# A change to a kernel

A Trainium2 kernel in Tile. Each change is traced through the code before it is run; then its result is given, and at the end why.

## The inputs

From the reference program:

~~~python
D_MODEL = 1024
BATCH = 1
SEQ = 1024
DEPTH = 1
H_R = 8
N_R = 64
C_R = H_R * N_R
DECAY_LORA = 64
AAA_LORA = 64
GATE_LORA = 128
RW_SIZES = (C_R, C_R, C_R, DECAY_LORA, AAA_LORA, GATE_LORA)
RW_COLS = sum(RW_SIZES)
LNX_EPS = 64e-5
H_M = 4
DK_M = 64
DV_M = 128
C_MQK = H_M * DK_M
C_MV = H_M * DV_M
ML_SIZES = (C_MQK, C_MQK, C_MV, C_MV, H_M, H_M)
ML_COLS = sum(ML_SIZES)
QK_CONV = 4
CHUNK = 64
GATE_CAP = 15.0
N_IN = RW_COLS + ML_COLS
D_MIX = C_R + C_MV
D_FF = 2816
FFN_CONV = 3
NORM_EPS = 1e-6
_first_inputs = first_inputs
_narrow_inputs = first_inputs
D_RNN = 1024
RNN_BLOCKS = 8
RNN_BLOCK_W = D_RNN // RNN_BLOCKS
CONV_W = 4
LRU_C = 8.0
N_HEADS = 8
QK_NOPE = 128
QK_ROPE = 64
QK_DIM = QK_NOPE + QK_ROPE
V_DIM = 128
Q_LORA = 256
KV_LORA = 256
ROPE_THETA = 10000.0
Q_BLOCK = 128
N_GROUPS = 8
EXPERTS_PER_GROUP = 8
N_EXPERTS = N_GROUPS * EXPERTS_PER_GROUP
TOP_K = 2
D_EXPERT = 256
MOE_BLOCK = 128
EPS = 1e-6
_drawn_inputs = setup_inputs
def setup_inputs(seed=0):
    out = dict(first_inputs(seed))
    for name, value in second_inputs(seed + 1).items():
        if name != "x":
            out[name + "_2"] = value
    return out
def setup_inputs(seed=0):
    import zlib
    import numpy as np
    out = dict(_drawn_inputs(seed))
    spreads = {}
    factors = {'conv_b_2': 7.234,
     'lru_ba_2': 64.0,
     'lru_bx_2': 64.0,
     'q_norm_g_2': 8.0,
     'kv_norm_g_2': 8.0,
     'qk_norm_q_g_2': 8.0,
     'qk_norm_k_g_2': 8.0,
     'router_bg_2': 64.0,
     'router_be_2': 64.0,
     'lru_wa_2': 4.461,
     'norm2_g_2': 4.715}
    for name, (base, spread) in spreads.items():
        noise = np.random.default_rng([zlib.crc32(name.encode()), seed]).standard_normal(out[name].shape)
        drawn = base * np.exp(spread * noise) if base else spread * noise
        out[name] = __import__('jax').numpy.asarray(drawn.astype(out[name].dtype))
    for name, factor in factors.items():
        out[name] = (out[name] * factor).astype(out[name].dtype)
    return out
~~~

## The kernel

This version passes the check below. Parts that the changes do not touch are left out, as marked.

~~~python
import numpy as np
from contextlib import ExitStack, contextmanager
import concourse.bass as bass
import concourse.tile as tile
import concourse.bacc as bacc
from concourse import mybir
F32 = mybir.dt.float32
F32R = mybir.dt.float32r
I32 = mybir.dt.int32
BF16 = mybir.dt.bfloat16
AF = mybir.ActivationFunctionType
OP = mybir.AluOpType
# ... lines 13 to 19 left out
EPS = 1e-6
# ... lines 21 to 29 left out
def _cols(*parts):
    out, at = [], 0
    for name, a in parts:
# ... lines 33 to 36 left out
        out.append(c)
# ... lines 38 to 44 left out
def _const(group, **arrays):
    out, at = [], 0
    for name, a in arrays.items():
# ... lines 48 to 51 left out
        out.append(a)
# ... lines 53 to 78 left out
        before=(np.arange(128)[None, :] > p),
# ... lines 80 to 89 left out
def layout(inp):
# ... lines 91 to 99 left out
    params.append(("router_b", np.concatenate([rb, np.zeros(56, rb.dtype)])))
    gq, gk = f["qk_norm_q_g_2"][0], f["qk_norm_k_g_2"][0]
    for n, g in (("q", gq), ("k", gk)):
        params.append(("gn" + n, g[:128]))
        params.append(("gr" + n, np.concatenate([g[128:160], g[160:192], g[160:192], g[128:160]])))
# ... lines 105 to 151 left out
class Bg:
    def __init__(self, gen):
        self.gen, self.live = gen, True
    def step(self):
        if not self.live:
            return None
        try:
            return next(self.gen)
# ... lines 160 to 166 left out
class Stream:
    def __init__(self, kern, pool, act, tag="w", kt=4, lag=2, bufs=3):
        self.k, self.pool, self.act, self.tag, self.kt, self.lag, self.bufs = kern, pool, act, tag, kt, lag, bufs
        self.jobs, self.tiles = [], []
# ... lines 171 to 175 left out
    def add(self, src, halves, evac, act=None):
        kc, m = src.shape[1], src.shape[2]
        first = len(self.tiles)
        for k in range(0, kc, self.kt):
            self.tiles.append((src[:, k:min(kc, k + self.kt)], min(kc, k + self.kt) - k, m))
        self.jobs.append((first, len(self.tiles) - first, m, halves, evac, act or self.act))
# ... lines 182 to 190 left out
    def split(self):
# ... lines 192 to 195 left out
        _, n, m = self.tiles[i]
# ... lines 197 to 202 left out
    def run(self):
        nc = self.k.nc
        j = 0
        while j < len(self.jobs):
            first, nt, m, halves, evac, (ah, al) = self.jobs[j]
            for hi, hf in enumerate(halves):
                ps = self.k.pg.tile([128, 512], F32, name="g", tag="g")
                n, total = 0, 3 * sum(self.tiles[first + t][1] for t in range(nt))
                for t in range(nt):
# ... lines 212 to 226 left out
                    if hi == len(halves) - 1:
                        del self.hl[first + t]
                        self.late.append([1, lambda: self.nsplit < len(self.tiles) and self.split()])
                self.late.append([self.lag, lambda e=evac, h=hf, p=ps, d=j + (hi == len(halves) - 1): (
# ... lines 231 to 235 left out
    def later(self, steps, fn):
        self.late.append([steps, fn])
    def step(self):
        try:
            return next(self.gen)
        except StopIteration:
            return None
    def until(self, job):
        while self.done < job and self.step() is not None:
            pass
class Kern:
    def __init__(self, nc, tc, I, ctx):
        self.nc, self.tc, self.I = nc, tc, I
# ... lines 249 to 253 left out
        for name, bufs in pools:
# ... lines 255 to 269 left out
        group, at, n = CST[name]
        return self.cst[group][:, at:at + n]
    def P(self, name, c=None):
        at, n = PCOLS[name]
        return self.pcol[:, at:at + n] if c is None else self.pcol[:, at + c:at + c + 1]
    def rsqrt(self, pool, y, t, tag="rs"):
        nc = self.nc
        u = pool.tile(list(t.shape), F32, name=tag + "u", tag=tag + "u")
        nc.vector.tensor_scalar(y.bitcast(I32), t.bitcast(I32), -0.5, 1597463007.0, op0=OP.mult, op1=OP.add)
        for _ in range(3):
            nc.vector.tensor_tensor(u, y, y, op=OP.mult)
            nc.vector.scalar_tensor_tensor(u, u, -0.5, t, op0=OP.mult, op1=OP.mult)
            nc.vector.scalar_tensor_tensor(y, u, 1.5, y, op0=OP.add, op1=OP.mult)
# ... lines 283 to 286 left out
    def norm_T(self, src, gname, HT, LT, pool, halves=(0, 1), pre=None, rows=None):
        nc = self.nc
        for half in halves:
            ss = pool.tile([128, 4], F32, name="ss")
            r = pool.tile([128, 4], F32, name="rr")
            xs = []
            for i in range(4):
# ... lines 294 to 296 left out
                nc.scalar.activation(junk, src[half * 4 + i], AF.Square, accum_out=ss[:, i:i + 1])
            nc.vector.tensor_scalar(ss, ss, 1.0 / D, EPS, op0=OP.mult, op1=OP.add)
            self.rsqrt(pool, r, ss)
            for i in range(4):
                x = pool.tile([128, D], F32, name="xs", bufs=4)
                nc.vector.tensor_scalar(x, src[half * 4 + i], r[:, i:i + 1], None, op0=OP.mult)
                xs.append(x)
                if rows is not None:
                    rows(half * 4 + i, x)
            for c in range(KC):
                ps = self.pm.tile([128, 4, 128], F32, name="tp", tag="m")
# ... lines 308 to 315 left out
    def weave(self, fg, bg, budget):
        wait = {id(g): 0 for g in fg}
        live = list(fg)
        owed = 0.0
        rounds = 0
        while live:
            rounds += 1
            for g in list(live):
                if wait[id(g)] > 0:
                    wait[id(g)] -= 1
                    continue
                try:
                    wait[id(g)] = (next(g) or 1) - 1
                except StopIteration:
                    live.remove(g)
            owed = min(owed, 0.0) + budget
            while bg is not None and owed > 0:
                t = bg.step()
                if t is None:
                    break
                owed -= t
        return rounds
    @staticmethod
    def drain(g):
        while True:
            try:
                next(g)
# ... lines 343 to 354 left out
    def headsum(self, src):
        nc = self.nc
        ps = self.pm.tile([128, 4, 2], F32, name="hs", tag="m")
# ... lines 358 to 360 left out
    def headbc(self, col):
# ... lines 362 to 365 left out
        ps = self.pm.tile([128, 4, 128], F32, name="hb", tag="m")
# ... lines 367 to 369 left out
    def rwkv_setup(self, ctx):
# ... lines 371 to 384 left out
        rp = self.rp = ctx.enter_context(tc.tile_pool(name="rwk", bufs=1))
# ... lines 386 to 399 left out
    def rwkv_s1(self, p, hf, rkv, U):
        nc, pm, rp = self.nc, self.pm, self.rp
        r, k, v = rkv
# ... lines 403 to 410 left out
        zps = pm.tile([128, 512], F32, name="z", tag="m")
# ... lines 412 to 417 left out
        aps = pm.tile([128, 512], F32, name="a", tag="m")
# ... lines 419 to 424 left out
        ss = rp.tile([128, 4, 2], F32, name="kss", bufs=1)
        nc.vector.tensor_scalar(ss, hs, 1e-24, None, op0=OP.max)
# ... lines 427 to 434 left out
        nc.gpsimd.tensor_tensor(rn, ss, self.mhalf.rearrange("p (a b) -> p a b", a=4), op=OP.pow)
# ... lines 436 to 475 left out
        ps = pm.tile([128, 8, 64], F32, name="vt", tag="m")
# ... lines 477 to 483 left out
        for g in range(2):
            cs = slice(4 * g, 4 * g + 4)
            ps = pm.tile([128, 4, 128], F32, name="bt", tag="m")
# ... lines 487 to 495 left out
        for g in range(2):
            cs = slice(4 * g, 4 * g + 4)
            gp = [pm.tile([128, 4, 128], F32, name=f"G{h}", tag="m") for h in range(2)]
# ... lines 499 to 528 left out
    def rwkv_inverse(self, A, AB, U):
        nc, pm, rp = self.nc, self.pm, self.rp
# ... lines 531 to 551 left out
        for g in range(8 // n):
# ... lines 553 to 558 left out
            def mm(lhs, rhs, nm):
                ps = pm.tile([128, n, 128], F32, name=nm, tag="m")
# ... lines 561 to 578 left out
    def rwkv_s2(self, p, hf, U, S):
        nc, pm, pc_, rp = self.nc, self.pm, self.pc, self.rp
# ... lines 581 to 615 left out
        y = W("y", tag="po")
# ... lines 617 to 621 left out
        sq = W("sq2", tag="po")
# ... lines 623 to 627 left out
        ss = rp.tile([128, 4, 2], F32, name="yss", bufs=1)
        rn = rp.tile([128, 4, 2], F32, name="yrn", bufs=1)
        nc.vector.tensor_scalar(ss, hs, 1.0 / 64, LNX_EPS, op0=OP.mult, op1=OP.add)
        nc.gpsimd.tensor_tensor(rn, ss, self.mhalf.rearrange("p (a b) -> p a b", a=4), op=OP.pow)
# ... lines 632 to 637 left out
        out = W("yo", tag="po")
# ... lines 639 to 656 left out
    def mlstm(self, mp, pmT, start, chunk):
        nc, pm, pc = self.nc, self.pm, self.pc
# ... lines 659 to 664 left out
        ps = pm.tile([128, 8, 64], F32, name="gt", tag="m")
# ... lines 666 to 669 left out
        for dst, at, j in ((ig, 0, 0), (z, 32, 4)):
# ... lines 671 to 681 left out
        for nm, src in (("lf", lf), ("ig", ig)):
            rows[nm] = rpool.tile([4, 1024], F32, name=nm + "r")
            for hf in range(2):
                ps = pm.tile([4, 4, 128], F32, name="gr", tag="m")
# ... lines 686 to 724 left out
        for nm, src in (("ib", ib), ("ws", wsa), ("em", m)):
            ps = pm.tile([128, 8, 4], F32, name="gc", tag="m")
# ... lines 727 to 736 left out
        big = bctx.enter_context(self.tc.tile_pool(name="mbig", bufs=1))
        qk = []
        for i in range(2):
# ... lines 740 to 742 left out
            qk.append(raw)
        qT, qS, kT = [], [], []
        cw = big.tile([128, 20], F32, name="cw")
        at = PCOLS["qk_conv_w"][0]
# ... lines 747 to 751 left out
        for i in range(4):
            f = 0.0625 if i < 2 else 0.5
            raw = qk[i]
            if i + 2 < 4:
# ... lines 756 to 758 left out
                qk.append(nx)
# ... lines 760 to 771 left out
            if i < 2:
                y = big.tile([128, 1024], F32, name=f"qs{i}")
                nc.gpsimd.tensor_tensor(y, x, SCb[:, i], op=OP.mult)
                qT.append(x)
                qS.append(y)
            else:
                kT.append(x)
# ... lines 779 to 789 left out
        nxt = fetch(0)
# ... lines 791 to 793 left out
        for c in range(8):
            tk = slice(c * 128, (c + 1) * 128)
            R1b, vraw, so = nxt
            if c < 7:
                nxt = fetch(c + 1)
            ps = pm.tile([128, 4, 128], F32, name="vt", tag="m")
# ... lines 800 to 823 left out
            if c < 7:
                ps = pm.tile([128, 2, 128], F32, name="kt", tag="m")
# ... lines 826 to 830 left out
            nd = [pc.tile([128, 2, 129], F32, name="nd", tag="ch", bufs=2) for _ in range(2)]
# ... lines 832 to 837 left out
            if c < 7:
                cp = pm.tile([128, 2, 129], F32, name="cs", tag="m")
# ... lines 840 to 849 left out
            ss = big.tile([128, 4], F32, name="mss", bufs=2)
# ... lines 851 to 858 left out
            for h in range(4):
                nc.scalar.activation(junk, nd[h % 2][:, h // 2, 0:128], AF.Square, scale=rec[:, h:h + 1],
                                     accum_out=ss[:, h:h + 1])
            nc.vector.tensor_scalar(ss, ss, 1.0 / 128, EPS, op0=OP.mult, op1=OP.add)
            self.rsqrt(big, rs, ss, "mrs")
# ... lines 864 to 872 left out
            ps = pm.tile([128, 4, 128], F32, name="ht", tag="m")
# ... lines 874 to 897 left out
    def load_T(self, pool, src, tag, bufs, rbufs=2):
# ... lines 899 to 904 left out
    def block1(self):
        nc, tc, I = self.nc, self.tc, self.I
# ... lines 907 to 909 left out
        with ExitStack() as c1:
# ... lines 911 to 913 left out
            with tc.tile_pool(name="nm", bufs=2) as nm:
                xt = []
                def pre(i):
                    x = nm.tile([128, 1024], F32, name="x", bufs=4)
                    nc.sync.dma_start(x, I["x"][i * 128:(i + 1) * 128])
                    xt.append(x)
# ... lines 920 to 926 left out
        with tc.tile_pool(name="wo", bufs=1) as wo, tc.tile_pool(name="mp", bufs=1) as mp:
            todo = []
            bg = Bg(self.w_out(wo, x1, todo))
            self.weave([self.mlstm(mp, pmT, bg.until, lambda *a: todo.append(a))], bg, 0.8)
            bg.until(True)
        self.ffn(x1)
        with tc.tile_pool(name="fin", bufs=2) as fp:
# ... lines 934 to 936 left out
            ss = fp.tile([128, 8], F32, name="ss", bufs=1)
            r = fp.tile([128, 8], F32, name="rr", bufs=1)
            for i in range(8):
                junk = fp.tile([128, 1024], F32, name="junk", bufs=1)
                nc.scalar.activation(junk, x1[i], AF.Square, accum_out=ss[:, i:i + 1])
            nc.vector.tensor_scalar(ss, ss, 1.0 / D, EPS, op0=OP.mult, op1=OP.add)
            self.rsqrt(fp, r, ss)
            for i in range(8):
                nc.vector.scalar_tensor_tensor(x1[i], x1[i], r[:, i:i + 1], g, op0=OP.mult, op1=OP.mult)
    def rwkv_all(self, ctx, st, wk, pmT):
        nc, I = self.nc, self.I
# ... lines 948 to 957 left out
        rkv = {}
        def rw_jobs(u):
            p, hf = units[u]
            for i, nm in enumerate("krv"):
                def ev(hf, ps, nm=nm):
                    t = rkv[u, nm] = rp.tile([128, 512], F32, name=nm + "T", bufs=2)
# ... lines 964 to 985 left out
        for t in range(9):
            fg = []
            if t > 0:
                fg.append(self.rwkv_s2(*units[t - 1], U.pop(t - 1), S[units[t - 1][0]]))
            if t < 8:
                U[t] = {}
                fg.append(self.rwkv_s1(*units[t], [rkv.pop((t, n)) for n in "rkv"], U[t]))
            self.weave(fg, st, 0.7)
# ... lines 994 to 996 left out
    def w_out(self, wo, x1, todo):
        nc, I = self.nc, self.I
        pend = []
        def add(tt, hf, p):
# ... lines 1001 to 1003 left out
            pend.append(lambda: nc.vector.tensor_tensor(xs, xs, p, op=OP.add))
# ... lines 1005 to 1013 left out
        for k in range(4):
# ... lines 1015 to 1018 left out
            ps.append((yh, yl) + W(k))
# ... lines 1020 to 1035 left out
    def ffn(self, x1):
        nc, tc, I = self.nc, self.tc, self.I
        with ExitStack() as c1:
            HT, LT = self.act_tiles()
            wk = c1.enter_context(tc.tile_pool(name="wk2", bufs=2))
            with tc.tile_pool(name="nm2", bufs=2) as nm:
# ... lines 1042 to 1072 left out
            for j in range(NJ):
                st.add(I["w_ffn_up"][j], (0, 1), ev_a(j))
                jobs.append(st.add(I["w_ffn_up"][NJ + j], (0, 1), ev_b(j)))
            for g in range(NJ // G):
                js = range(g * G, g * G + G)
                wd = []
                for j in js:
                    wd.append(self.load_T(fk, I["w_ffn_down"][j], "wd", G))
# ... lines 1081 to 1094 left out
    def colsum(self, ps, sq, parts, start, stop, at=0):
# ... lines 1096 to 1098 left out
    def block2(self):
        nc, tc, I = self.nc, self.tc, self.I
# ... lines 1101 to 1106 left out
        with ExitStack() as cp:
            self.psum(cp, ("pg", 3), ("pm", 5))
# ... lines 1109 to 1111 left out
            with tc.tile_pool(name="nm3", bufs=2) as nm:
# ... lines 1113 to 1118 left out
    def branches(self, act):
        nc, tc, I = self.nc, self.tc, self.I
        with ExitStack() as c1:
# ... lines 1122 to 1176 left out
            def gate(n, g, q, xh, xl, out):
                wh, wl = hs["w", n]
                ps = self.pm.tile([128, 512], F32, name="gps", tag="m")
# ... lines 1180 to 1184 left out
                a, s = W("la", 1, "xl"), th[0]
                nc.scalar.activation(a, th[0], AF.Exp, scale=col(0, n), bias=col(0, n))
                nc.scalar.activation(s, th[0], AF.Tanh, scale=col(1, n), bias=col(1, n))
                nc.scalar.activation(s, s, AF.Sqrt, scale=0.25)
                nc.vector.scalar_tensor_tensor(x, th[1], 1.0, x, op0=OP.add, op1=OP.mult)
                nc.vector.scalar_tensor_tensor(s, a, 1.0, s, op0=OP.add, op1=OP.mult)
                nc.vector.tensor_tensor(x, x, s, op=OP.mult)
                h = W("lh")
                nc.vector.tensor_tensor_scan(h, a, x, 0.0, op0=OP.mult, op1=OP.add)
                hs[n] = h
            def ev_y(n):
                def ev(hf, ps):
                    if hf == 0:
                        hs["y", n] = W("yy"), W("ty", 1, "xh")
                    cs = slice(hf * 512, hf * 512 + 512)
                    y, t = (z[:, cs] for z in hs["y", n])
                    nc.scalar.activation(y, ps, AF.Copy)
                    nc.scalar.activation(t, ps, AF.Square)
                    nc.gpsimd.tensor_scalar(t, t, 0.044715, 1.0, op0=OP.mult, op1=OP.add)
                    nc.gpsimd.tensor_tensor(t, t, y, op=OP.mult)
                    if hf == 1:
                        st.later(6, lambda: gelu(n))
                return ev
            def gelu(n):
                y, t = hs["y", n]
                nc.scalar.activation(t, t, AF.Tanh, scale=GELU_C)
                nc.vector.scalar_tensor_tensor(y, t, 1.0, y, op0=OP.add, op1=OP.mult)
                nc.vector.scalar_tensor_tensor(y, y, 0.5, hs.pop(n), op0=OP.mult, op1=OP.mult)
                self.split(y, GH[:, n], GL[:, n])
            for i in range(5):
                st.add(I["w_in_2"][i], (0, 1), ev_c(i))
            for n in range(8):
                st.add(I["w_in_2"][5 + n], (0, 1), ev_x(n))
                st.add(I["w_in_2"][13 + n], (0, 1), ev_y(n))
            def ev_b(n):
                def ev(hf, ps):
                    o = lp.tile([128, 512], F32, name="co", bufs=4)
                    nc.scalar.activation(o, ps, AF.Tanh, scale=0.5)
                    nc.gpsimd.tensor_scalar(o, o, 0.5, 0.5, op0=OP.mult, op1=OP.add)
                    nc.sync.dma_start(self.sbd[n][:, hf * 512:hf * 512 + 512], o)
                return ev
            def ev_a(n):
                def ev(hf, ps):
                    o = hs["ga", n, hf] = lp.tile([128, 512], F32, name="ga", tag="co", bufs=4)
                    nc.scalar.activation(o, ps, AF.Tanh, scale=0.5)
                    nc.gpsimd.tensor_scalar(o, o, 0.5, 0.5, op0=OP.mult, op1=OP.add)
                return ev
            def ev_o(n):
                def ev(hf, ps):
                    o = hs.pop(("ga", n, hf))
                    nc.vector.tensor_tensor(o, o, ps, op=OP.mult)
                    nc.sync.dma_start(self.mad[n][:, hf * 512:hf * 512 + 512], o)
                return ev
            for n in range(8):
                st.add(I["w_in_2"][29 + n], (0, 1), ev_b(n))
            for n in range(8):
                st.add(I["w_in_2"][21 + n], (0, 1), ev_a(n))
                st.add(I["w_rnn_o"][n], (0, 1), ev_o(n), (GH, GL))
            st.until(10 ** 6)
    def attention(self):
        nc, tc, I = self.nc, self.tc, self.I
        with ExitStack() as c1:
            self.psum(c1, ("ps", 2), ("pm", 2), ("pg", 1), ("po", 1))
            ap = self.ap = c1.enter_context(tc.tile_pool(name="att", bufs=1))
            R = lambda nm, n=8: ap.tile([128, n], F32, name=nm)
            big = lambda nm: ap.tile([128, 2, 1024], F32R, name=nm)
            self.cq = [big("cqH"), big("cqL")]
            self.ckv = [big("ckvH"), big("ckvL")]
            self.rq, self.rkv, self.kpss = R("rq"), R("rkv"), R("kpss")
            self.krd = ap.tile([128, 8, 128], F32, name="krd")
            self.tabq = ap.tile([128, 1024], F32, name="tabq")
            self.mask = ap.tile([128, 256], BF16, name="maskb")
            self.idb = ap.tile([128, 128], BF16, name="identb")
            nc.vector.tensor_copy(self.mask, self.C("mcaus"))
            nc.vector.tensor_copy(self.idb, self.ident)
            self.att_w = {}
            self.att_load(0)
            with tc.tile_pool(name="asetup", bufs=1) as sp:
                self.att_setup(sp)
            self.hp = c1.enter_context(tc.tile_pool(name="heads", bufs=2))
# ... lines 1265 to 1274 stand in the diff
        out.append((yield from g))
    def att_load(self, h):
        t = []
        for nm in ("w_uq", "w_ukv"):
            w = self.ap.tile([128, 2, 256], F32, name=nm, bufs=2)
            self.nc.sync.dma_start(w, self.I[nm][h])
            t.append(w)
        self.att_w[h] = t
    def att_setup(self, sp):
        nc, I = self.nc, self.I
        W = lambda nm, bufs=1, tag=None: sp.tile([128, 1024], F32, name=nm, tag=tag or nm, bufs=bufs)
        c = []
        for i in range(5):
            t = W("c", 5)
            nc.sync.dma_start(t, self.cqd[i])
            c.append(t)
        pos = sp.tile([128, 1024], I32, name="pos")
        src = I["positions_2"]
        nc.sync.dma_start(pos, bass.AP(tensor=src.tensor, offset=src.offset, ap=[[0, 128], [1, 1024]]))
        ang, n = W("ang"), W("turns")
        nc.vector.tensor_copy(ang, pos)
        nc.vector.tensor_scalar(ang, ang, self.C("freq"), None, op0=OP.mult)
        nc.vector.tensor_scalar(n, ang, 1 / (2 * np.pi), None, op0=OP.mult)
        nc.vector.tensor_scalar(n, n, MAGIC, None, op0=OP.add)
        nc.vector.tensor_scalar(n, n, MAGIC, None, op0=OP.subtract)
        for k in TWO_PI:
            nc.vector.scalar_tensor_tensor(ang, n, -k, ang, op0=OP.mult, op1=OP.add)
        base = W("rope", tag="turns")
        lo, hi = slice(0, 64), slice(64, 128)
        nc.scalar.activation(base[lo], ang[lo], AF.Sin, scale=0.5)
        nc.scalar.activation(base[hi], ang[hi], AF.Sin)
        nc.scalar.activation(base[lo], base[lo], AF.Square)
        nc.vector.tensor_scalar(base[lo], base[lo], -2.0, 1.0, op0=OP.mult, op1=OP.add)
        nc.vector.tensor_scalar(base[hi], base[hi], self.C("sign")[hi], None, op0=OP.mult)
        nc.vector.tensor_scalar(self.tabq, base, self.P("grq", 0), None, op0=OP.mult)
        tabk = W("tabk", tag="ang")
        nc.vector.tensor_scalar(tabk, base, self.P("grk", 0), None, op0=OP.mult)
        ss = sp.tile([128, 3, 8], F32, name="css")
        for j, (src, g, dst) in enumerate((((c[0], c[1]), "q_norm_g_2", self.cq), ((c[2], c[3]), "kv_norm_g_2", self.ckv),
                                           ((c[4],), None, None))):
            sq = []
            for t in src:
                q = W("sq", 2)
                nc.scalar.activation(q, t, AF.Square)
                sq.append(q)
            ps = self.pm.tile([128, 8], F32, name="cs", tag="m")
            for i in range(8):
                for k, q in enumerate(sq):
                    kp = 64 if g is None else 128
                    nc.tensor.matmul(ps[:, i:i + 1], lhsT=q[:kp, i * 128:i * 128 + 128], rhs=self.C("one")[:kp],
                                     start=k == 0, stop=k == len(sq) - 1)
            if g is None:
                nc.vector.tensor_copy(self.kpss, ps)
                continue
            nc.vector.tensor_scalar(ss[:, j], ps, 1.0 / 256, EPS, op0=OP.mult, op1=OP.add)
            self.rsqrt(sp, self.rq if j == 0 else self.rkv, ss[:, j])
            for k, t in enumerate(src):
                h = dst[0][:, k]
                nc.scalar.activation(h, t, AF.Copy, scale=self.P(g, k))
                nc.vector.scalar_tensor_tensor(dst[1][:, k], t, self.P(g, k), h.bitcast(F32), op0=OP.mult, op1=OP.subtract)
        t = c[4]
        nc.vector.tensor_tensor(t, t, tabk, op=OP.mult)
        for g in range(2):
            ps = self.pm.tile([128, 4, 128], F32, name="kr", tag="m")
            for i in range(4):
                a = (4 * g + i) * 128
                nc.tensor.matmul(ps[:, i], lhsT=t[:, a:a + 128], rhs=self.C("id2"), start=True, stop=True)
            nc.scalar.activation(self.krd[:, 4 * g:4 * g + 4], ps, AF.Copy)
    def att_prep(self, h):
        nc, hp, ap = self.nc, self.hp, self.ap
        wq, wkv = [], []
        for src, dst in zip(self.att_w.pop(h), (wq, wkv)):
            for nm in ("H", "L"):
                dst.append(ap.tile([128, 2, 256], F32R, name="w" + ("q" if dst is wq else "kv") + nm, bufs=1))
            self.split(src, *dst)
        if h < 7:
            self.att_load(h + 1)
        P2 = lambda nm: [hp.tile([128, 1024], F32R, name=nm + x) for x in "HL"]
        kn, kp, qn, qp = P2("kn"), P2("kp"), P2("qn"), P2("qp")
        V = [hp.tile([128, 8, 128], F32R, name="v" + x) for x in "HL"]
# ... lines 1355 to 1361 stand in the diff
            for j in range(2):
                n = 0
                for k in range(2):
                    for a, b in PASS:
# ... lines 1366 to 1372 stand in the diff
                nc.scalar.activation(junk[:, :128], ps[:, j, 0:128], AF.Square, accum_out=ss[:, i:i + 1])
                nc.scalar.activation(V[0][:, i], ps[:, j, 128:], AF.Copy, scale=r)
# ... lines 1375 to 1381 stand in the diff
        for q in range(2):
            cs = slice(q * 512, q * 512 + 512)
            for c in range(2):
                ps = self.pg.tile([128, 512], F32, name="qps", tag="g")
                n = 0
                for k in range(2):
                    for a, b in PASS:
# ... lines 1389 to 1395 stand in the diff
                    nc.scalar.activation(sq[:, cs], ps, AF.Square)
                    nc.vector.scalar_tensor_tensor(qn[1][:, cs], ps, g, qn[0][:, cs].bitcast(F32),
                                                   op0=OP.mult, op1=OP.subtract)
                else:
                    nc.vector.tensor_tensor(trot[:, cs], ps, self.tabq[:, cs], op=OP.mult)
# ... lines 1401 to 1421 stand in the diff
                             start=False, stop=True)
        yield 1
        qs = hp.tile([128, 8], F32, name="qs")
        nc.vector.tensor_tensor(t1, qss, self.rq, op=OP.mult)
        nc.vector.tensor_tensor(t1, t1, self.rq, op=OP.mult)
        nc.vector.tensor_scalar(t1, t1, 1.0 / 192, EPS, op0=OP.mult, op1=OP.add)
        self.rsqrt(hp, qs, t1)
        nc.vector.scalar_tensor_tensor(qs, qs, 192.0 ** -0.5, self.rq, op0=OP.mult, op1=OP.mult)
        for src, dst, g in ((kraw, kn, True), (kr, kp, False)):
            for q in range(2):
# ... lines 1432 to 1438 stand in the diff
                    g_ = self.P("gnk", 0)
                    nc.scalar.activation(dst[0][:, cs], ps, AF.Copy, scale=g_)
                    nc.vector.scalar_tensor_tensor(dst[1][:, cs], ps, g_, dst[0][:, cs].bitcast(F32),
                                                   op0=OP.mult, op1=OP.subtract)
# ... lines 1443 to 1448 stand in the diff
        kn, kp, qn, qp, V, qs = kq
        pend = None
        PASS = ((0, 0), (0, 1), (1, 0))
        def scores(p, j):
            t = 2 * p + j
            w = (2 * p + 2) * 128
            tk = slice(t * 128, t * 128 + 128)
            ps = self.ps.tile([128, 1024], F32, name="S", tag="s")
            for c0 in range(0, w, 512):
                c1 = min(w, c0 + 512)
                o = ps[:, c0:c1]
                n = 0
                for a, b in PASS:
                    for q, k in ((qn, kn), (qp, kp)):
                        nc.tensor.matmul(o, lhsT=q[a][:, tk], rhs=k[b][:, c0:c1], start=n == 0,
                                         stop=n == 5 and c1 < w)
                        n += 1
                if c1 == w:
                    m = w - 256 if j == 0 else w - 128
                    nc.tensor.matmul(ps[:, m:w], lhsT=self.idb, rhs=self.mask[:, :w - m], start=False, stop=True)
            st = hp.tile([128, 4], F32, name="sst", bufs=4)
            nc.vector.tensor_reduce(st[:, 0:1], ps[:, :w], axis=AX.X, op=OP.max)
            nc.vector.scalar_tensor_tensor(st[:, 1:2], st[:, 0:1], -1.0, qs[:, t:t + 1], op0=OP.mult, op1=OP.mult)
            P = hp.tile([128, 1024], F32, name="P", bufs=4)
            nc.scalar.activation(P[:, :w], ps[:, :w], AF.Exp, scale=qs[:, t:t + 1], bias=st[:, 1:2],
                                 accum_out=st[:, 2:3])
            nc.vector.reciprocal(st[:, 3:4], st[:, 2:3])
            nc.gpsimd.tensor_scalar(P[:, :w], P[:, :w], st[:, 3:4], None, op0=OP.mult)
            return P
        def values(p, Ps):
            ops = self.po.tile([128, 256], F32, name="ops", tag="o")
            late = []
            for k in range(p + 1):
                ps = self.pm.tile([128, 2, 2, 128], F32, name="pt", tag="m")
                for i in range(2):
                    for j in range(2):
                        a = (2 * k + i) * 128
                        nc.tensor.transpose(ps[:, i, j], Ps[j][:, a:a + 128], self.ident)
                pt = [hp.tile([128, 2, 256], F32R, name="pt" + x, bufs=3) for x in "HL"]
                src = ps.rearrange("p i j t -> p i (j t)")
                nc.scalar.activation(pt[0], src, AF.Copy)
                nc.vector.tensor_tensor(pt[1], src, pt[0].bitcast(F32), op=OP.subtract)
                late.append((k, pt))
                if len(late) > 1:
                    acc(ops, *late.pop(0), p)
                yield 1
            acc(ops, *late.pop(0), p)
            o = hp.tile([128, 256], F32, name="oev", bufs=2)
            nc.scalar.activation(o, ops, AF.Copy)
            nc.sync.dma_start(self.oTd[h][:, p * 256:p * 256 + 256], o)
        def acc(ops, k, pt, p):
            for i in range(2):
                for n, (a, b) in enumerate(PASS):
                    nc.tensor.matmul(ops, lhsT=V[a][:, 2 * k + i], rhs=pt[b][:, i], start=k == 0 and i == 0 and n == 0,
                                     stop=k == p and i == 1 and n == 2)
        last = None
        for p in range(4):
            Ps = []
            for j in range(2):
                Ps.append(scores(p, j))
                yield 1
            if last is not None:
                yield from values(*last)
            last = (p, Ps)
        yield from values(*last)
    def merge(self):
        nc, tc, I = self.nc, self.tc, self.I
        self.x2p = self.ctx.enter_context(tc.tile_pool(name="x2p", bufs=1))
        self.x2 = [self.x2p.tile([128, 1024], F32, name=f"x2_{i}") for i in range(8)]
        for i in range(8):
            nc.sync.dma_start(self.x2[i], self.fbd[i])
        with ExitStack() as c1:
            self.psum(c1, ("pg", 4), ("pm", 4))
            mp = c1.enter_context(tc.tile_pool(name="mrg", bufs=1))
            M = [mp.tile([128, 8, 1024], F32R, name="M" + x) for x in "HL"]
            with ExitStack() as c2:
                op = c2.enter_context(tc.tile_pool(name="oT", bufs=1))
                O = [op.tile([128, 8, 1024], F32R, name="O" + x) for x in "HL"]
                wk = c2.enter_context(tc.tile_pool(name="wk4", bufs=2))
                for h in range(8):
# ... lines 1529 to 1537 left out
                nxt = {0: fetch(0)}
                def ev(n):
                    def f(hf, ps):
                        if hf == 0 and n < 7:
                            nxt[n + 1] = fetch(n + 1)
                        ma, sb = nxt[n]
# ... lines 1544 to 1551 left out
            with tc.tile_pool(name="wo2", bufs=1) as wp:
                for hf in range(2):
                    cs = slice(hf * 512, hf * 512 + 512)
                    parts = []
                    for k in range(8):
# ... lines 1557 to 1561 left out
                        parts.append((M[0][:, k], M[1][:, k], h, l))
# ... lines 1563 to 1565 left out
    def moe_tables(self):
        nc, tc = self.nc, self.tc
        self.tab = self.dram.tile([NBLK * CAP * 64, 4], I32, name="tab")
        with tc.tile_pool(name="tabi", bufs=1) as tp:
# ... lines 1570 to 1573 left out
    def router(self):
        nc, tc, I = self.nc, self.tc, self.I
        self.u2d = self.dram.tile([T, D], F32, name="u2d")
        with ExitStack() as c1:
            self.psum(c1, ("pg", 4), ("pm", 4))
            rp = c1.enter_context(tc.tile_pool(name="rt", bufs=1))
# ... lines 1580 to 1590 left out
            with tc.tile_pool(name="nm4", bufs=2) as nm:
# ... lines 1592 to 1595 left out
                for half in range(2):
# ... lines 1597 to 1606 left out
                    pt = self.pm.tile([128, 4, 72], F32, name="lgt", tag="m")
# ... lines 1608 to 1611 left out
    def route(self, rp, lg):
# ... lines 1613 to 1653 left out
        for o in (o1, o2):
            a = V(f"A{len(A)}", 8, 8, 8)
            tt(a, og[:, :, :, None].to_broadcast([128, 8, 8, 8]), o[:, :, None, :].to_broadcast([128, 8, 8, 8]), op=OP.mult)
            A.append(a.rearrange("p t g j -> p t (g j)"))
# ... lines 1658 to 1663 left out
        rk = self.pm.tile([128, 8, 64], F32, name="rank", tag="m")
        for i in range(8):
            nc.tensor.matmul(rk[:, i], lhsT=self.C("before"), rhs=S[:, i], start=True, stop=False)
            nc.tensor.matmul(rk[:, i], lhsT=self.C("ones"), rhs=run[:, i], start=False, stop=True)
        cnt = self.pm.tile([64, 1], F32, name="cnt", tag="m")
# ... lines 1669 to 1682 left out
        slot = rp.tile([128, 8, 2], I32, name="slot")
# ... lines 1684 to 1699 left out
        for i in range(8):
            for k in range(2):
# ... lines 1702 to 1707 left out
                prev.append(d)
    def moe(self, out):
        nc, tc, I = self.nc, self.tc, self.I
        self.yb = self.dram.tile([2 * T, D], F32, name="yb")
        with ExitStack() as c1:
            self.psum(c1, ("py", 1), ("pg", 2), ("pm", 4))
# ... lines 1714 to 1757 left out
        with tc.tile_pool(name="fin2", bufs=3) as fp:
# ... lines 1759 to 1765 left out
    def moe_load(self, src):
        t = []
        for i, s in enumerate((src[0][:, 0:2048], src[0][:, 2048:4096], src[1])):
            w = self.mp.tile([128, 2048], F32, name="wraw", bufs=5)
            self.nc.sync.dma_start(w, s)
            t.append(w)
# ... lines 1772 to 1793 left out
    def moe_xT(self, x):
# ... lines 1795 to 1797 left out
        for g in range(2):
            ps = self.pm.tile([128, 4, CAP], F32, name="xt", tag="m")
# ... lines 1800 to 1821 left out
    def moe_hT(self, h):
# ... lines 1823 to 1825 left out
        ps = self.pm.tile([128, 2, CAP], F32, name="ht", tag="m")
# ... lines 1827 to 1841 left out
    def moe_out(self, ps, row):
# ... lines 1843 to 1850 left out
        if self.scat is not None:
            self.scat.append(d)
    def moe_rest(self):
        nc, tc, mp, I = self.nc, self.tc, self.mp, self.I
# ... lines 1855 to 1857 left out
        at = mp.tile([64, nb], F32, name="atf")
# ... lines 1859 to 1863 left out
        ps = self.pm.tile([64, 2], F32, name="lp", tag="m")
        nc.tensor.matmul(ps[:, 0:1], lhsT=self.C("before")[:64, :64], rhs=n, start=True, stop=True)
# ... lines 1866 to 1893 left out
def build(nc, tc, I, out):
    with ExitStack() as ctx:
# ... lines 1896 to 1900 left out
        with ExitStack() as c1:
            k.psum(c1, ("pg", 2), ("pm", 2), ("pc", 1))
# ... lines 1903 to 1909 left out
    arrays, I = {}, {}
    for name, a in layout(inputs).items():
        a = arrays[f"in_{name}_dram"] = np.ascontiguousarray(a)
        I[name] = nc.dram_tensor(f"in_{name}_dram", a.shape, mybir.dt.from_np(a.dtype), kind="ExternalInput").ap()
# ... lines 1914 to 1918 left out
~~~

## The check

Each version is built for the chip and then run in the instruction-level simulator with its race detector on. The run must end, and the outputs must be finite and agree with the reference within bounds. A version can fail by a data race, a semaphore race, a deadlock, NaN or inf, wrong values, a read of memory that it has not written, or a refusal by the build. The simulator fills memory that was never written with NaN and refuses most reads of bytes that still belong to an earlier tile. Tile gives a tile its slot at its first write; tiles of one tag take their slots in the order in which the code first writes them, while other ready work may be reordered; a deadlock over slots is found when the kernel is built.

## Change 1, to the kernel above

~~~diff
--- before.py
+++ after.py
@@ -1265,10 +1265,15 @@
             kq = self.drain(self.att_prep(0))
             for h in range(8):
                 nxt = []
-                fg = [self.att_head(h, kq)]
-                if h < 7:
-                    fg.append(self.collect(self.att_prep(h + 1), nxt))
-                self.weave(fg, None, 0)
+                prep = self.collect(self.att_prep(h + 1), nxt) if h < 7 else iter(())
+                owed = 0.0
+                for _ in self.att_head(h, kq):
+                    owed += 0.62
+                    if owed >= 1:
+                        owed -= 1
+                        next(prep, None)
+                for _ in prep:
+                    pass
                 kq = nxt[0] if nxt else None
     @staticmethod
     def collect(g, out):
@@ -1355,7 +1360,6 @@
         kraw = hp.tile([128, 8, 128], F32, name="kraw", bufs=1)
         ss = hp.tile([128, 8], F32, name="hss")
         junk = hp.tile([128, 512], F32, name="hjunk", bufs=1)
-        yield 1
         PASS = ((0, 0), (0, 1), (1, 0))
         for t in range(0, 8, 2):
             ps = self.pg.tile([128, 2, 256], F32, name="kv", tag="g")
@@ -1366,7 +1370,6 @@
                         nc.tensor.matmul(ps[:, j], lhsT=self.ckv[a][:, k, (t + j) * 128:(t + j + 1) * 128],
                                          rhs=wkv[b][:, k], start=n == 0, stop=n == 5)
                         n += 1
-            yield 1
             for j in range(2):
                 i = t + j
                 r = self.rkv[:, i:i + 1]
@@ -1375,7 +1378,21 @@
                 nc.vector.scalar_tensor_tensor(V[1][:, i], ps[:, j, 128:], r, V[0][:, i].bitcast(F32),
                                                op0=OP.mult, op1=OP.subtract)
             nc.vector.tensor_copy(kraw[:, t:t + 2], ps[:, :, 0:128])
-        qss = self.po.tile([128, 8], F32, name="qss", tag="o")
+            yield 1
+        t1 = hp.tile([128, 8], F32, name="kt1")
+        inv = hp.tile([128, 8], F32, name="kinv")
+        kn_s = hp.tile([128, 8], F32, name="kns")
+        nc.vector.tensor_tensor(t1, ss, self.rkv, op=OP.mult)
+        nc.vector.tensor_tensor(t1, t1, self.rkv, op=OP.mult)
+        nc.vector.tensor_tensor(t1, t1, self.kpss, op=OP.add)
+        nc.vector.tensor_scalar(t1, t1, 1.0 / 192, EPS, op0=OP.mult, op1=OP.add)
+        self.rsqrt(hp, inv, t1)
+        nc.vector.tensor_tensor(kn_s, inv, self.rkv, op=OP.mult)
+        kr = hp.tile([128, 8, 128], F32, name="krot", bufs=1)
+        for i in range(8):
+            nc.gpsimd.tensor_scalar(kraw[:, i], kraw[:, i], kn_s[:, i:i + 1], None, op0=OP.mult)
+        for i in range(8):
+            nc.gpsimd.tensor_scalar(kr[:, i], self.krd[:, i], inv[:, i:i + 1], None, op0=OP.mult)
         sq = hp.tile([128, 1024], F32, name="qsq", bufs=1)
         sqr = hp.tile([64, 1024], F32, name="qsr", bufs=1)
         trot = hp.tile([128, 1024], F32, name="trot", bufs=1)
@@ -1389,7 +1406,6 @@
                         nc.tensor.matmul(ps, lhsT=wq[b][:, k, c * 128:c * 128 + 128], rhs=self.cq[a][:, k, cs],
                                          start=n == 0, stop=n == 5)
                         n += 1
-                yield 1
                 if c == 0:
                     g = self.P("gnq", 0)
                     nc.scalar.activation(qn[0][:, cs], ps, AF.Copy, scale=g)
@@ -1401,21 +1417,8 @@
                     nc.scalar.activation(sqr[:, cs], ps[:64], AF.Square)
                     nc.scalar.activation(qp[0][:, cs], trot[:, cs], AF.Copy)
                     nc.gpsimd.tensor_tensor(qp[1][:, cs], trot[:, cs], qp[0][:, cs].bitcast(F32), op=OP.subtract)
-        t1 = hp.tile([128, 8], F32, name="kt1")
-        inv = hp.tile([128, 8], F32, name="kinv")
-        kn_s = hp.tile([128, 8], F32, name="kns")
-        nc.vector.tensor_tensor(t1, ss, self.rkv, op=OP.mult)
-        nc.vector.tensor_tensor(t1, t1, self.rkv, op=OP.mult)
-        nc.vector.tensor_tensor(t1, t1, self.kpss, op=OP.add)
-        nc.vector.tensor_scalar(t1, t1, 1.0 / 192, EPS, op0=OP.mult, op1=OP.add)
-        self.rsqrt(hp, inv, t1)
-        nc.vector.tensor_tensor(kn_s, inv, self.rkv, op=OP.mult)
-        yield 1
-        kr = hp.tile([128, 8, 128], F32, name="krot", bufs=1)
-        for i in range(8):
-            nc.gpsimd.tensor_scalar(kraw[:, i], kraw[:, i], kn_s[:, i:i + 1], None, op0=OP.mult)
-        for i in range(8):
-            nc.gpsimd.tensor_scalar(kr[:, i], self.krd[:, i], inv[:, i:i + 1], None, op0=OP.mult)
+                yield 1
+        qss = self.pm.tile([128, 8], F32, name="qss", tag="m")
         for i in range(8):
             nc.tensor.matmul(qss[:, i:i + 1], lhsT=sq[:, i * 128:i * 128 + 128], rhs=self.C("one"), start=True, stop=False)
             nc.tensor.matmul(qss[:, i:i + 1], lhsT=sqr[:, i * 128:i * 128 + 128], rhs=self.C("one")[:64],
@@ -1432,7 +1435,6 @@
                 ps = self.pg.tile([128, 4, 128], F32, name="ktp", tag="g")
                 for i in range(4):
                     nc.tensor.transpose(ps[:, i], src[:, 4 * q + i], self.ident)
-                yield 1
                 cs = slice(q * 512, q * 512 + 512)
                 ps = ps.rearrange("p a b -> p (a b)")
                 if g:
@@ -1443,6 +1445,7 @@
                 else:
                     nc.scalar.activation(dst[0][:, cs], ps, AF.Copy)
                     nc.vector.tensor_tensor(dst[1][:, cs], ps, dst[0][:, cs].bitcast(F32), op=OP.subtract)
+                yield 1
         return kn, kp, qn, qp, V, qs
     def att_head(self, h, kq):
         nc, hp = self.nc, self.hp
~~~

### Trace

1. The hunks in order.
 - Attention loop: `weave` is replaced by a hand loop that runs `att_head(h, kq)` and steps `prep` at 0.62 per head step, then drains it. It touches emission order only.
 - `att_prep`, K/V part: the early `yield 1` and the one between matmuls and evacuation go. One yield now follows the evacuation of the `kv` tile (pool `pg`, tag `g`, one slot).
 - The `qss` allocation leaves `po` tag `o`. The block for `t1`, `inv`, `kn_s`, `kr` and the scaling of `kraw` moves up to directly after the K/V loop.
 - Query part: the yield moves from before to after the evacuation.
 - `qss` is now `self.pm.tile([128, 8], F32, name="qss", tag="m")`.
 - Transpose part: the yield moves behind the evacuation of `ktp` (tag `g`).

2. Does the new loop still hand over the results? `collect` ends with `out.append((yield from g))`, so the tuple reaches `nxt` when `prep` is exhausted. Prep yields 4 (K/V) + 4 (query) + 1 (`qss`) + 4 (transposes) = 13 times. The head yields 8 for scores and 1+2+3+4 = 10 in `values`, 18 in all. 18 × 0.62 = 11.16, so 11 calls to `next` occur inside the loop. `for _ in prep: pass` then takes the last two yields and the return. For h = 7, `prep` is `iter(())`, `next(prep, None)` returns None, and `kq` becomes None after its last use. The list `nxt[0]` exists for every h < 7.

3. The moved block: is every byte it reads already written? `ss[:, i:i + 1]` is the `accum_out` for `i = t + j`: t = 0 gives 0 and 1, t = 4 gives 4 and 5, t = 6 gives 6 and 7. All eight columns exist after the loop. `kraw[:, t:t + 2]` likewise fills blocks 0 to 7 before the in-place scale by `kn_s`. `self.rkv`, `self.kpss` and `self.krd` come from `att_setup`, which precedes every `att_prep`. The block needs nothing from the query part: it names neither `sq`, `sqr`, `trot` nor `qss`. Its position is therefore legal as data flow.

4. Is `t1` damaged between its two uses? First use: `t1` feeds `rsqrt(hp, inv, t1)`. Second use begins with `nc.vector.tensor_tensor(t1, qss, self.rq, op=OP.mult)`, a full overwrite of [128, 8]. The earlier reads are in `rsqrt`, and Tile tracks write-after-read on the tile. `inv` is consumed by `kn_s` and `kr` and is separate. The values match the old formula.

5. Operands of the moved instructions. The GpSimd lines read `kraw`, `self.krd`, `kn_s` and `inv`, all SBUF. `t1 = qss * rq` is Vector work with one PSUM tensor and one SBUF tensor, inside the one-PSUM-input limit that the Trainium skill gives in "PSUM — Partial Sum Buffer". The Vector operands start at partition 0, so quadrants agree. The GpSimd scale of `kraw` works on the same partitions it reads, and Tile makes the waits.

6. PSUM space and bank sharing. `self.psum(c1, ("ps", 2), ("pm", 2), ("pg", 1), ("po", 1))` with `S` of 1024 fp32 = 4 KiB, two banks: 4 + 2 + 1 + 1 = 8 banks. `qss` takes 32 bytes inside an existing one-bank slot of `m`, the size of `pt` (2·2·128·4 = 2048 bytes). Nothing grows, and two live tiles do not share a bank.

7. Accumulation in `qss`. For each i, a `start=True, stop=False` matmul is followed at once by `start=False, stop=True` on the same column. Each start clears the bits of the whole bank, but column i − 1 is already complete and clearing leaves data alone, as the Trainium skill says in the same page. Column 0 survives columns 1 to 7. K is 128 from `sq` and 64 from `sqr` with `self.C("one")[:64]`; both are fully written by q = 0 and 1 over 512 columns each.

8. Suspicion: `qss` now shares two slots with `pt`, and a yield lies between its matmuls and its read. Can this lock? Call n of `next(prep)` comes at head step ceil(n/0.62): call 1 at 2, call 5 at 9, call 9 at 15, call 10 at 17. Call 9 writes `qss`; call 10 reads it into `t1`. Head steps: p = 0 scores 1, 2; p = 1 scores 3, 4; values(0) 5; scores 6, 7; values(1) 8, 9; scores 10, 11; values(2) 12 to 14; values(3) 15 to 18.

9. The order of first writes in `m` near there is `pt` k = 0 (step 15), `qss`, `pt` k = 1 (step 16), `pt` k = 2 (step 17), then the read of `qss`. Say k = 0 has slot 0 and `qss` slot 1. k = 1 takes slot 0 after `nc.scalar.activation(pt[0], src, ...)` and the subtract of k = 0, neither of which needs `qss`. k = 2 takes slot 0 once k = 1 is evacuated, or slot 1 once `t1` has read `qss`. In the second case the read is later in the code, but it needs only the `qss` matmuls, `self.rq` and the old `t1`, none of which comes after `pt` k = 2. It is ready work that the scheduler may place first. No cycle closes: `pt` k = 1 and k = 2 can both go through slot 0, each freed by its own evacuation, while `qss` holds slot 1.

10. Does `ops` interact? It is held in `po` from the first `acc` to `nc.scalar.activation(o, ops, AF.Copy)`. `qss` no longer waits for this single slot, so one dependency between prep and head disappears.

11. Tag `g`, one slot: each `kv`, `qps` and `ktp` tile is filled and read within one prep step, with the yield after. The head uses no `g` tile. The next first write waits only on readers already emitted.

12. One- and two-slot SBUF tags. `kraw` and `krot` have one slot; their last readers are the transposes of the same prep, exhausted before the next prep begins. `kn`, `kp`, `qn`, `qp`, `v` and `qs` have two: head h reads one set while prep h + 1 writes that of head h − 1, whose loop has ended. Prep starts at head step 2, after the previous iteration is wholly emitted. `P` has four slots and at most the two of `last` plus two new ones live.

13. The removed yields carried no waits; they are Python points only. `att_load(h + 1)` still follows the split of head h's weights, with two slots per name, and `self.att_w.pop(h)` finds head h + 1's entry because `att_prep(h)` finished first.

14. Weighing: the data flow is unchanged, no space grows, and the reordering leaves every reader behind its writer. The riskiest access is `qss` in the two-slot tag `m`, closed by `nc.vector.tensor_tensor(t1, qss, self.rq, op=OP.mult)`, which depends on nothing issued behind the waiting `pt` tile. The forecast is a pass, with a slot deadlock as the remaining risk.

Verdict before the run: it passes the check (chance of passing: 90 in 100).

### Result

The version passed the check.

## Why change 1 passed

A near version deadlocked:

~~~text
DeadlockException: Deadlock detected!
Tile ops_17006 (needed by I-17041, InstMatmult from kernel.py::1505) is waiting for a slot of tag 'o' of pool 'po' (bufs=1); all of that tag's slots are held by qss_16860.
If the tiles on a line above must be live at the same time, raise bufs= for their tag or give some of them another tag.
  line 1918, in kernel: with tile.TileContext(nc) as tc:
~~~

From that version to this one:

~~~diff
--- before.py
+++ after.py
@@ -1394,5 +1394,4 @@
         for i in range(8):
             nc.gpsimd.tensor_scalar(kr[:, i], self.krd[:, i], inv[:, i:i + 1], None, op0=OP.mult)
-        qss = self.po.tile([128, 8], F32, name="qss", tag="o")
         sq = hp.tile([128, 1024], F32, name="qsq", bufs=1)
         sqr = hp.tile([64, 1024], F32, name="qsr", bufs=1)
@@ -1420,4 +1419,5 @@
                     nc.gpsimd.tensor_tensor(qp[1][:, cs], trot[:, cs], qp[0][:, cs].bitcast(F32), op=OP.subtract)
                 yield 1
+        qss = self.pm.tile([128, 8], F32, name="qss", tag="m")
         for i in range(8):
             nc.tensor.matmul(qss[:, i:i + 1], lhsT=sq[:, i * 128:i * 128 + 128], rhs=self.C("one"), start=True, stop=False)
~~~

The weak place is `qss`, which is written at call 9 of `prep` (after head step 15) and read at call 10 (after step 17). Between them `att_head` emits step 16, where `values(3)` first writes `ops`.

In the near version `qss` sits in `po`, tag `o`, one slot. The message says that `ops_17006`, needed by the matmul I-17041, waits while `qss_16860` holds every slot.

Likely cycle: the blocked `acc` matmul stands ahead of the transposes of `pt` k = 2 in code order. Vector's subtract for k = 2 needs those transposes, and `tensor_tensor(t1, qss, self.rq` comes after it on Vector. The message prints only the slot edge.

The line that keeps this version right is `qss = self.pm.tile([128, 8], F32, name="qss", tag="m")`. `pm` has two slots: `qss` holds one while `pt` k = 1 and k = 2 pass through the other, each freed by its own evacuation. `ops` has `po` to itself.

The kernel before the change also used tag `o`. There `weave` ran one step of each generator per round: `qss` was written in round 11 and read in round 12, and `ops` of `values(2)` was first written in round 13. The 0.62 pacing, with two fewer yields ahead of `qss` in `att_prep`, removed that protection.

On a chip. No chip run of this version is shown, and a pass in the simulator leaves that open.

The trace in hindsight. The forecast was right. Steps 8 and 9 decided it: their call and step counts recount correctly, and the path "k = 2 takes slot 0 once k = 1 is evacuated" is what holds.

Step 9 is false in "It is ready work that the scheduler may place first". In the near version the read has the same needs and the same place, yet `qss` was never freed. The closing reason in step 14 repeats this guess; the spare slot is what closes the risk.

Step 10 saw that `qss` no longer waits for the `o` slot, but not the reverse: `ops` waiting on `qss`. The pass settles the slot-deadlock doubt left in step 14.

To carry over. When the interleaving of two generators changes, list what the other emits between a tile's first write and its last read, and check that the pool tag has a slot for those tiles without that read being moved earlier.
